# A change to a kernel

A Trainium2 kernel in raw Bass. Each change is traced through the code before it is run; then its result is given, and at the end why.

## The inputs

From the reference program:

~~~python
D_MODEL = 1024
BATCH = 1
SEQ = 512
DEPTH = 1
N_HEADS = 8
HEAD_DIM = 64
N_KV_GROUPS = 2
HEADS_PER_GROUP = N_HEADS // N_KV_GROUPS
ATTN_WIDTH = N_HEADS * HEAD_DIM
KV_WIDTH = N_KV_GROUPS * HEAD_DIM
CMP_BLOCK = 32
CMP_STRIDE = 16
CMP_HIDDEN = 128
SEL_BLOCK = 64
SEL_TOP = 16
WINDOW = 512
Q_CHUNK = 64
FORCE_BONUS = 1.0e4
NEG_INF = -1.0e30
CONV_CH = 512
CONV_WIDTH = 31
FFN_DIM = 2816
FFN_CONV_WIDTH = 3
NORM_EPS = 1e-6
IN_SIZES = (ATTN_WIDTH, KV_WIDTH, KV_WIDTH, KV_WIDTH, KV_WIDTH, KV_WIDTH, KV_WIDTH,
            3 * N_HEADS, 2 * CONV_CH, 2 * D_MODEL)
N_IN = sum(IN_SIZES)
MIX_WIDTH = D_MODEL
ATTN_HEAD_DIM = 64
ATTN_WIDTH_2 = MIX_WIDTH // 2
ATTN_HEADS = ATTN_WIDTH_2 // ATTN_HEAD_DIM
ATTN_KV_HEADS = ATTN_HEADS // 4
ATTN_KV_WIDTH = ATTN_KV_HEADS * ATTN_HEAD_DIM
WINDOW_2 = 128
ATTN_BLOCK = 128
HGRN_KEY_DIM = 128
HGRN_WIDTH = MIX_WIDTH - ATTN_WIDTH_2
HGRN_HEADS = HGRN_WIDTH // HGRN_KEY_DIM
HGRN_VAL_DIM = HGRN_WIDTH // HGRN_HEADS
N_MOD = 6
def setup_inputs(seed=0):
    out = dict(first_inputs(seed))
    for name, value in second_inputs(seed + 1).items():
        if name != "x":
            out[name + "_2"] = value
    return out
def setup_inputs(seed=0):
    import zlib
    import numpy as np
    out = dict(_drawn_inputs(seed))
    spreads = {}
    factors = {'cmp_pe_k': 8.0,
     'cmp_pe_v': 2.763,
     'conv_dw_b': 3.592,
     'conv_ln_g': 2.725,
     'conv_ln_b': 7.485,
     'ffn_dw_b': 3.975,
     'mix_norm_g_2': 4.079,
     'b_in_2': 3.925,
     'attn_sinks_2': 64.0,
     'attn_out_g_2': 23.265,
     'hgrn_lb_logits_2': 8.0,
     'hgrn_out_g_2': 7.863,
     'ffn_norm_g_2': 3.659,
     'conv_b_2': 26.377}
    for name, (base, spread) in spreads.items():
        noise = np.random.default_rng([zlib.crc32(name.encode()), seed]).standard_normal(out[name].shape)
        drawn = base * np.exp(spread * noise) if base else spread * noise
        out[name] = __import__('jax').numpy.asarray(drawn.astype(out[name].dtype))
    for name, factor in factors.items():
        out[name] = (out[name] * factor).astype(out[name].dtype)
    return out
~~~

## The kernel

This version passes the check below. Parts that the changes do not touch are left out, as marked.

~~~python
import itertools
import numpy as np
import concourse.bass as bass
from concourse import mybir
from contextlib import ExitStack
F32 = mybir.dt.float32
F32R = mybir.dt.float32r
U8 = mybir.dt.uint8
ALU = mybir.AluOpType
ACT = mybir.ActivationFunctionType
AX = mybir.AxisListType
P = 128
D = 1024
T = 512
KD = D // P
QT = T // P
HEADS = 8
DH = 64
PAIRS = HEADS // 2
CMP_BLOCK, CMP_STRIDE = 32, 16
NCMP = (T - CMP_BLOCK) // CMP_STRIDE + 1
# ... lines 22 to 70 left out
    at, where = 0, {}
# ... lines 72 to 120 left out
def build(nc, a, out):
# ... lines 122 to 125 left out
    with ctx:
        base = (nc.sbuf_base + 63) // 64 * 64
        end = nc.sbuf_usable_end
# ... lines 129 to 138 left out
        def sem(name):
            return nc.alloc_semaphore(name)
# ... lines 141 to 144 left out
        h_hi = sb("h_hi", [P, KD, T], F32R)
        msk_f = sb("msk_f", [P, DH], at=offset[0])
        yT = sb("yT", [P, KD, T], at=offset[0])
        h_lo = sb("h_lo", [P, KD, T], F32R)
        ident = sb("ident", [P, P])
# ... lines 150 to 154 left out
        hn = sb("hn", [P, 2, T])
# ... lines 156 to 164 left out
        gates = sb("gates", [P, QT, 24])
        g1 = sb("g1", [P, KD], at=late_at)
        offset[0] = late_at
        mask = sb("mask", [P, len(LEVELS), DH], U8)
# ... lines 169 to 176 left out
        w1 = [sb(f"w1_{n}", [P, CMP_BLOCK, P], at=mg_at + n * 16384) for n in range(2)]
# ... lines 178 to 186 left out
        w2 = sb("w2", [P, 2, DH])
        hc = sb("hc", [P, 3, 2, 2, 32])
# ... lines 189 to 195 left out
        blk = sb("blk", [P, 2, CMP_BLOCK, NCMP], at=sc_at + 8192)
        wg = sb("wg", [P, KD, 24], at=sc_at)
        wg_hi = sb("wg_hi", [P, KD, 24], F32R, at=sc_at + 1024)
        wg_lo = sb("wg_lo", [P, KD, 24], F32R, at=sc_at + 2048)
# ... lines 200 to 206 left out
        hbias = [[x[:, g, :] for g in range(2)] for x in (sq, hn)]
        sgt = [hn[:, n, :] for n in range(2)]
# ... lines 209 to 216 left out
        uv = hn
# ... lines 218 to 245 left out
        ps = [nc.alloc_psum_tensor(f"ps{i}", [P, 512], F32) for i in range(8)]
# ... lines 247 to 259 left out
        half_done, x_half, half_added, half_lo = sem("half_done"), sem("x_half"), sem("half_added"), sem("half_lo")
        n_lo = [sem("n_lo_even"), sem("n_lo_odd")]
        columns_summed, inverses_turned, mean_ready = sem("columns_summed"), sem("inverses_turned"), sem("mean_ready")
        sums_added = sem("sums_added")
        hid_done, hid_copied, gelu_parts, gelu_done = (
            sem("hid_done"), sem("hid_copied"), sem("gelu_parts"), sem("gelu_done"))
        cmp_kv_done, cmp_kv_copied = sem("cmp_kv_done"), sem("cmp_kv_copied")
        wg_split_hi, wg_split, gate_done, gate_ready = sem("wg_split_hi"), sem("wg_split"), sem("gate_done"), sem("gate_ready")
        sig_ready, cbias_ready = sem("sig_ready"), sem("cbias_ready")
        cqk_done, cx_ready, cexp_done, cp_ready = sem("cqk_done"), sem("cx_ready"), sem("cexp_done"), sem("cp_ready")
        hbias_ready, qk_done, scores_ready, exp_done, p_ready = (
            sem("hbias_ready"), sem("qk_done"), sem("scores_ready"), sem("exp_done"), sem("p_ready"))
        pc_turned, ps_turned, pw_turned = sem("pc_turned"), sem("ps_turned"), sem("pw_turned")
        pc_copied, ps_copied, pw_copied = sem("pc_copied"), sem("ps_copied"), sem("pw_copied")
        pv_done, o_copied = sem("pv_done"), sem("o_copied")
        tap_done, acc_added, ln_sum, ln_centred, ln_sq, ln_sqsum, ln_root, ln_norm, cv_ready, cv_hi_done, cv_lo_done = (
            sem("tap_done"), sem("acc_added"), sem("ln_sum"), sem("ln_centred"), sem("ln_sq"), sem("ln_sqsum"), sem("ln_root"),
# ... lines 277 to 300 left out
        v_turned, v_copied, hid_rows, hid_turned, sig_turned = (
            sem("v_turned"), sem("v_copied"), sem("hid_rows"), sem("hid_turned"), sem("sig_turned"))
# ... lines 303 to 315 left out
        def paired_columns(w, c0, i, u):
            return two_columns(w, [c0 + g * 256 + (i + m) * DH for m in range(2) for g in range(2)], u, DH)
        def paired_rows(w, c0, u, nk_dst=PAIRS, more=None):
            dst = raw[u % 2][:, 0:nk_dst * 256].rearrange("p (k n) -> p k n", k=nk_dst)
            got = [(dst[g * DH:(g + 1) * DH, 0:PAIRS, :],
                    w[g * 256:(g + 1) * 256, c0:c0 + 256].rearrange("(i d) n -> d i n", d=DH)) for g in range(2)]
# ... lines 322 to 405 left out
        def square2_of(q):
            k = q if q < KD else q - 2
            cols = slice(0, T) if q < 6 else COLS[q // KD]
            return k, cols, rstd[:, :] if q == 0 else hn[:, q % 2, cols]
        def square_of(q):
            k = q if q < KD else q - 4
            cols = slice(0, T) if q < 4 else COLS[q // KD]
            return k, cols, rstd[:, :] if q == 0 else (hn, sq)[k // 2 % 2][:, k % 2, cols]
        def piece_of(p):
            return p % KD, COLS[p // KD], ps[4 + p % 2][:, COLS[p // KD]]
        def normed_tile(norm, k):
            return hn[:, k % 2, :] if norm == 3 else (hn, sq)[k // 2 % 2][:, k % 2, :]
# ... lines 418 to 544 left out
        def _(sp):
# ... lines 546 to 560 left out
            sp.dma_start(w2[:, 0, :], a["cmp_k_w2"][0]).then_inc(misc_loaded, 16)
            sp.dma_start(w2[:, 1, :], a["cmp_v_w2"][0]).then_inc(misc_loaded, 16)
# ... lines 563 to 620 left out
        def _(pool):
            chain = [0]
            def link(ins):
                chain[0] += 1
                ins.then_inc(pool_chain, 1)
                pool.wait_ge(pool_chain, chain[0])
# ... lines 627 to 643 left out
            pool.affine_select(out=cvalid[:, :, :], in_=cvalid[:, :, :], compare_op=ALU.is_ge, fill=0.0,
                               base=1 - CMP_BLOCK, pattern=cpat, channel_multiplier=1).then_inc(consts, 1)
# ... lines 646 to 655 left out
            def norm_lo(norm, ks=range(1, KD, 2)):
                for k in ks:
                    pool.wait_ge(n_hi, HN_BASE[norm] + k + 1)
                    pool.tensor_tensor(h_lo[:, k, :], normed_tile(norm, k), h_hi[:, k, :].bitcast(F32),
# ... lines 660 to 684 left out
        def _(act):
            chain = [0]
            def link(ins):
                chain[0] += 1
                ins.then_inc(act_chain, 1)
                act.wait_ge(act_chain, chain[0])
            def hi(s):
# ... lines 692 to 699 left out
                act.activation(w_hi[s % 4][:, 0:nk, :], part[:, :, s % 2 * P:(s % 2 + 1) * P],
                               ACT.Copy).then_inc(hi_done, 1)
            def evac(s, dst, func=ACT.Copy, src=None, **kw):
# ... lines 703 to 729 left out
            def half_piece_hi(b, n, shift):
                k, cols, src = piece_of(n)
                act.wait_ge(normed, HALF_HN[b] + n + 1)
                if shift is None:
                    act.activation(h_hi[:, k, cols], src, ACT.Copy).then_inc(n_hi, 1)
                else:
                    act.activation(h_hi[:, k, cols], src, ACT.Identity, bias=shift(k)).then_inc(n_hi, 1)
# ... lines 737 to 765 left out
            def norm_hi(norm):
                for k in range(KD):
                    act.wait_ge(normed, HN_BASE[norm] + k + 1)
                    act.activation(h_hi[:, k, :], normed_tile(norm, k), ACT.Copy).then_inc(n_hi, 1)
# ... lines 770 to 772 left out
            for t in range(QT):
                act.wait_ge(x_loaded[t], 16)
                unused = (hn[:, :, :], sq[:, :, :], mg[:, 0:2, :], mg[:, 2:4, :])[t]
# ... lines 776 to 784 left out
            for k in range(4, KD):
                act.wait_ge(x_turned, k + 1)
                act.activation(xT[:, k, :], ps[k][:, :], ACT.Copy).then_inc(x_copied[1], 1)
# ... lines 788 to 792 left out
            act.activation(nq_bias[:, :], col("bq", 0, PAIRS), ACT.Copy, scale=-SCALE).then_inc(cond_ready, 1)
# ... lines 794 to 796 left out
            for h in range(HEADS):
                g, i = divmod(h, PAIRS)
                dst = cbias[:, g * 16:(g + 1) * 16, :].rearrange("p (t i) n -> p t i n", i=PAIRS)[:, :, i, :]
                act.activation(dst, cdist[:, :, :], ACT.Copy, scale=SLOPES[h]).then_inc(cbias_ready, 1)
            act.wait_ge(wg_loaded, 16)
            act.activation(wg_hi[:, :, :], wg[:, :, :], ACT.Copy).then_inc(wg_split_hi, 1)
            for n in range(2):
                act.wait_ge(n_lo[n], KD // 2)
            for s in range(S_U, S_CMP):
                if s:
                    hi(s + 4)
                if s % 4 >= 2:
# ... lines 809 to 812 left out
                    act.activation(sgt[j % 2], ps[BANK[s]][:, :], ACT.Sigmoid).then_inc(freed["act"], 1)
            for s in range(S_CMP, S_K):
                hi(s + 4)
            for s in range(S_K, S_Q):
                hi(s + 4)
                evac(s, kT[:, s - S_K, :] if s < S_V else sq[:, s - S_V, :])
            act.wait_ge(gate_done, 1)
            act.wait_ge(freed["dve"], FREED[S_U + 4][1])
            act.activation(hn[0:24, 0, :], ps[5][0:24, :], ACT.Sigmoid).then_inc(gate_ready, 1)
            for n in range(2):
                act.wait_ge(v_turned, n + 1)
                act.activation(vN[:, n, :, :].rearrange("p t n -> p (t n)"), ps[BANK[S_V + n]][:, :],
                               ACT.Copy).then_inc(v_copied, 1)
            def attention_hi(i):
                act.activation(att_hi[:, i, :], qT[:, i, :], ACT.Copy).then_inc(att_hi_done, 1)
            def head_bias(i):
                if i >= 2:
# ... lines 830 to 833 left out
                for g in range(2):
                    act.activation(hbias[i % 2][g], dist[:, :], ACT.Copy, scale=SLOPES[i + 4 * g]).then_inc(hbias_ready, 1)
# ... lines 836 to 838 left out
                    x = sc[:, j % 2, g, 0:(ITEMS1[j][1] + 1) * P]
                    act.activation(x, x, ACT.Exp, scale=-1.0, bias=stat[:, 2 * (j % 2) + g:2 * (j % 2) + g + 1],
                                   accum_out=stat[:, 4 + 2 * (j % 2) + g:5 + 2 * (j % 2) + g]).then_inc(exp_done, 1)
            for s in range(S_Q, S_MERGE):
                if s == S_Q + 1:
                    act.wait_ge(gelu_parts, 1)
                    act.activation(hc[:, 1, :, :, 0:NCMP], hc[:, 1, :, :, 0:NCMP], ACT.Tanh, scale=GELU_C).then_inc(gelu_done, 1)
                if s == S_Q + 2:
                    head_bias(0)
                hi(s + 4)
                evac(s, qT[:, s - S_Q, :], scale=-SCALE)
            exponentials(0)
            for c in range(2):
                act.wait_ge(cx_ready, c + 3)
                x = cp[:, c * 16:(c + 1) * 16, 0:NCMP]
                act.activation(x, x, ACT.Exp, scale=-1.0).then_inc(cexp_done, 1)
            for j in range(NI + 2):
# ... lines 856 to 861 left out
                if 1 <= j <= NI:
                    m = j - 1
                    L = (ITEMS1[m][1] + 1) * P
                    if ITEMS1[m][2]:
# ... lines 866 to 869 left out
                        act.activation(pcT[0:NCMP, :, :], ps[3][0:NCMP, 0:2 * P].rearrange("p (g n) -> p g n", g=2),
                                       ACT.Copy).then_inc(pc_copied, 1)
# ... lines 872 to 874 left out
                    act.activation(pT[:, m % 2, 0, 0:L], ps[6][:, 0:L], ACT.Copy).then_inc(ps_copied, 1)
# ... lines 876 to 892 left out
                if j >= 2 and (j - 1) % (2 * QT) == 0:
                    i = (j - 1) // (2 * QT) - 1
                    act.wait_ge(pv_done, 2 * QT * (i + 1))
                    act.activation(qT[:, i, :], ps[2][:, :], ACT.Copy).then_inc(o_copied, 1)
# ... lines 897 to 904 left out
            for c in range(CC):
# ... lines 906 to 909 left out
                act.activation(cv_hi[:, c, :], acc[:, c, :], ACT.Copy).then_inc(cv_hi_done, 1)
# ... lines 911 to 913 left out
            for s in range(S_CONV, S_OUT):
# ... lines 915 to 917 left out
                act.activation(h_hi[:, m, :], ps[BANK[s]][:, :], ACT.Copy, scale=0.5).then_inc(m_hi, 1)
            split_norm_act(0, S_UP)
            def ffn_act(s0, second):
# ... lines 921 to 923 left out
                with act.Fori(0, FT // 2) as i:
                    act.activation(scratch[:, :], eps_t[:, :], ACT.Silu)
                    for j in range(4):
# ... lines 927 to 932 left out
                        act.activation(w_hi[s % 4][:, :, :], part[:, :, s % 2 * P:(s % 2 + 1) * P],
                                       ACT.Copy).then_inc(hi_done, 1)
# ... lines 935 to 943 left out
                    for t in range(2):
                        act.wait_ge(prod_done, i * 2 + (second * FT + t + 1))
                        act.activation(g_hi[:, bass.ds(i * 2 + t, 1), :].rearrange("p a n -> p (a n)"),
                                       uv[:, t, :], ACT.Copy).then_inc(g_hi_done, 1)
# ... lines 948 to 1000 left out
            for s in range(S_FH, S_PAIRED + 1):
                if s < S_QH:
                    evac(s, hf[:, s - S_FH, :], ACT.Sigmoid, bias=col("bfh", s - S_FH))
# ... lines 1004 to 1014 left out
            def take_heads(hd):
                act.wait_ge(av_done, hd + 1)
                act.activation(hq[:, hd, :], ps[CHUNK_BANK[hd % 2]][:, :], ACT.Copy).then_inc(av_copied, 1)
# ... lines 1018 to 1022 left out
            for u in range(NS + 2):
# ... lines 1024 to 1036 left out
                for c in step_chunks(u):
                    if c >= N_SEL:
# ... lines 1039 to 1046 left out
                        act.activation(dst, src, ACT.Copy).then_inc(off_copied, 1)
# ... lines 1048 to 1054 left out
                if 1 <= u <= NS:
# ... lines 1056 to 1060 left out
                    act.activation(pT2[:, :, 0:L], ps[6][:, :].rearrange("p (g n) -> p g n", g=2)[:, :, 0:L],
                                   ACT.Copy).then_inc(t2_copied, 1)
                if u >= 2 and (u - 2) % QT == QT - 1:
                    i = (u - 2) // QT
                    act.wait_ge(pv2_done, QT * (i + 1))
                    act.activation(q2T[:, i, :], ps[2][:, :], ACT.Copy).then_inc(o2_copied, 1)
# ... lines 1067 to 1070 left out
                    act.activation((hn, sq)[i // 2][:, i % 2, :], q2T[:, i, :], ACT.Square).then_inc(n2_sq, 1)
# ... lines 1072 to 1084 left out
            def n2_part_hi(i):
                act.wait_ge(n2_norm, i + 1)
                act.activation(mixed_hi[:, i, :], q2T[:, i, :], ACT.Copy).then_inc(n2_hi, 1)
            def head_part_hi(hd):
                act.wait_ge(r_norm, hd + 1)
                act.activation(mixed_hi[:, PAIRS + hd, :], ps[HEAD_BANK[hd]][:, :], ACT.Copy).then_inc(r_hi, 1)
# ... lines 1091 to 1134 left out
        def _(dve):
            chain = [0]
            def link(ins):
                chain[0] += 1
                ins.then_inc(dve_chain, 1)
                dve.wait_ge(dve_chain, chain[0])
            def half_add(b, q):
# ... lines 1142 to 1145 left out
                dve.tensor_tensor(rstd[:, cols], src, rstd[:, cols], ALU.add).then_inc(half_added, 1)
# ... lines 1147 to 1156 left out
            def half_piece_lo(b, n, shift):
                k, cols, src = piece_of(n)
                dve.wait_ge(n_hi, HALF_HN[b] + n + 1)
                hi_part = h_hi[:, k, cols].bitcast(F32)
                if shift is None:
                    ins = dve.tensor_tensor(h_lo[:, k, cols], src, hi_part, ALU.subtract)
                else:
                    ins = dve.scalar_tensor_tensor(out=h_lo[:, k, cols], in0=src, scalar=shift(k), in1=hi_part,
                                                   op0=ALU.add, op1=ALU.subtract)
# ... lines 1166 to 1222 left out
            for k in range(KD + 2):
# ... lines 1224 to 1229 left out
                if k >= 2 and k % 2 == 0:
                    m = k - 2
                    dve.wait_ge(n_hi, HN_BASE[0] + m + 1)
                    dve.tensor_tensor(h_lo[:, m, :], normed_tile(0, m), h_hi[:, m, :].bitcast(F32),
# ... lines 1234 to 1246 left out
            link(dve.tensor_tensor(lower[:, 2, :], lower[:, 0, :], lower[:, 1, :], ALU.add))
            link(dve.reciprocal(lower[:, 2, :], lower[:, 2, :]))
            link(dve.tensor_tensor(lower[:, 2, :], lower[:, 0, :], lower[:, 2, :], ALU.mult))
            dve.tensor_scalar(lower[:, 3, :], lower[:, 2, :], -1.0, 1.0, ALU.mult, ALU.add)
            dve.wait_ge(wg_split_hi, 1)
            dve.tensor_tensor(wg_lo[:, :, :], wg[:, :, :], wg_hi[:, :, :].bitcast(F32), ALU.subtract).then_inc(wg_split, 1)
# ... lines 1253 to 1256 left out
            def taps(pair, m0, m1):
                for m in range(m0, m1):
                    for c in (2 * pair, 2 * pair + 1):
# ... lines 1260 to 1263 left out
                        if m == 0:
                            dve.wait_ge(tap_done, 2 * pair * CONV_W)
                            ins = dve.tensor_scalar(out, src, w, col("conv_dw_b", c), ALU.mult, ALU.add)
                        else:
                            dve.wait_ge(tap_done, 2 * pair * CONV_W + 2 * m + c % 2 - 1)
                            ins = dve.scalar_tensor_tensor(out=out, in0=src, scalar=w, in1=was, op0=ALU.mult, op1=ALU.add)
                        ins.then_inc(tap_done, 1)
            def row_minimum(j):
                i, t, b = ITEMS1[j]
                L = (t + 1) * P
                for g in range(2):
# ... lines 1275 to 1280 left out
                    dve.tensor_tensor_reduce(out=sc[:, j % 2, g, 0:L], in0=ps[4 + g][:, 0:L],
                                             in1=hbias[i % 2][g][:, (QT - 1 - t) * P:T], scale=1.0, scalar=3.0e38,
                                             op0=ALU.add, op1=ALU.min, accum_out=stat[:, q:q + 1])\
# ... lines 1284 to 1292 left out
            for n in range(2):
                dve.wait_ge(tile_done, S_CMP + n + 1)
                src = ps[BANK[S_CMP + n]]
                pe_v = col(("pe_k", "pe_v")[n], 0, CMP_BLOCK)
                for half in range(2):
                    b = blk[:, n, half * 16:(half + 1) * 16, :]
                    tok = src[:, half * 16:half * 16 + NCMP * CMP_STRIDE].rearrange("p (m i) -> p i m", i=CMP_STRIDE)
                    ins = dve.tensor_tensor(b, tok, pe_v[:, half * 16:(half + 1) * 16].unsqueeze(2)
                                            .to_broadcast([P, 16, NCMP]), ALU.add)
                ins.then_inc(freed["dve"], 1)
            dve.wait_ge(freed["dve"], FREED[S_U + 5][1])
# ... lines 1304 to 1315 stand in the diff
            dve.scalar_tensor_tensor(out=H(1), in0=H(1), scalar=1.0, in1=hid, op0=ALU.add, op1=ALU.mult).then_inc(gelu_parts, 1)
            dve.wait_ge(gelu_done, 1)
            dve.scalar_tensor_tensor(out=H(2), in0=H(1), scalar=1.0, in1=hid, op0=ALU.add, op1=ALU.mult).then_inc(hid_copied, 1)
            taps(1, 18, 20)
            dve.wait_ge(cmp_kv_done, 1)
            dve.tensor_scalar(kcT[:, 0:NCMP], ps[7][:, 0:NCMP], 0.5, None, ALU.mult)
            dve.tensor_scalar(vcN[0:NCMP, :], ps[7][0:NCMP, 64:64 + P], 0.5, None, ALU.mult).then_inc(cmp_kv_copied, 1)
            def compressed_scores(pairs):
                half = slice(2 * pairs, 2 * pairs + 2)
                by_head = lambda v: v.rearrange("p (t i) m -> p t i m", i=PAIRS)[:, :, half, 0:NCMP]
                for g in range(2):
                    x = by_head(cp[:, g * 16:(g + 1) * 16, :])
                    dve.wait_ge(cqk_done, 2 * pairs + g + 1)
                    link(dve.tensor_tensor(x, by_head(ps[6 + g][:, :].rearrange("p (n m) -> p n m", m=32)),
                                           by_head(cbias[:, g * 16:(g + 1) * 16, :]), ALU.add))
                    low = stat[:, 32 + 16 * g:48 + 16 * g].rearrange("p (t i) -> p t i", i=PAIRS)[:, :, half]
                    link(dve.tensor_reduce(low, x, AX.X, ALU.min))
                    dve.tensor_tensor(x, x, low.unsqueeze(3).to_broadcast([P, QT, 2, NCMP]),
                                      ALU.subtract).then_inc(cx_ready, 1)
            taps(1, 20, 24)
            dve.wait_ge(cbias_ready, HEADS)
# ... lines 1337 to 1340 left out
            def compressed_weights(g, part):
                x = cp[:, g * 16:(g + 1) * 16, 0:NCMP]
                low = stat[:, 32 + 16 * g:48 + 16 * g]
                if part:
                    for t in range(QT):
                        xt = cp[:, g * 16 + t * 4:g * 16 + t * 4 + 4, 0:NCMP]
                        v = cvalid[:, t, 0:NCMP].unsqueeze(1).to_broadcast([P, 4, NCMP])
                        ins = dve.tensor_tensor(xt, xt, v, ALU.mult)
                    ins.then_inc(cp_ready, 1)
                    return
                dve.wait_ge(cexp_done, g + 1)
                link(dve.tensor_reduce(low, x, AX.X, ALU.add))
                link(dve.reciprocal(low, low))
                dve.wait_ge(sig_ready, 1)
                gc = gates[:, :, 12 * g:12 * g + 12].rearrange("p t (i c) -> p t i c", c=3)[:, :, :, 0]
                by_tile = low.rearrange("p (t i) -> p t i", t=QT)
                link(dve.tensor_tensor(by_tile, by_tile, gc, ALU.mult))
                link(dve.tensor_tensor(x, x, low.unsqueeze(2).to_broadcast([P, 16, NCMP]), ALU.mult))
            def scaled_weights(j):
                i, t, b = ITEMS1[j]
                q = 2 * (j % 2)
                dve.wait_ge(exp_done, 2 * j + 2)
                link(dve.reciprocal(stat[:, 8 + q:10 + q], stat[:, 4 + q:6 + q]))
                for g in range(2):
                    x = sc[:, j % 2, g, 0:(t + 1) * P]
                    n = 12 * g + 3 * i + 1 + b
                    ins = dve.tensor_scalar(x, x, stat[:, 8 + q + g:9 + q + g], gates[:, t, n:n + 1], ALU.mult, ALU.mult)
                ins.then_inc(p_ready, 1)
            scaled_weights(0)
            for j in range(1, NI + 1):
                if j < NI:
                    row_minimum(j)
                if j < 5:
                    compressed_weights((j - 1) // 2, (j - 1) % 2)
                if 4 <= j and IN_PSUM[1] + j - 4 < CONV_W:
                    taps(1, IN_PSUM[1] + j - 4, IN_PSUM[1] + j - 3)
                c = j - LN_ADD + 1
                if 1 <= c < CC:
# ... lines 1379 to 1381 left out
                    dve.tensor_tensor(rstd[:, :], acc[:, 0, :] if c == 1 else rstd[:, :], acc[:, c, :],
                                      ALU.add).then_inc(acc_added, 1)
                c = j - LN_SQUARE - 1
                if 1 <= c < CC:
# ... lines 1386 to 1388 left out
                    dve.tensor_tensor(z[:, 0, 0:T], z[:, 0, 0:T], z[:, c, 0:T], ALU.add).then_inc(acc_added, 1)
# ... lines 1390 to 1397 left out
                if j in LN_MEAN:
# ... lines 1399 to 1401 left out
                    for c in range(CC):
                        dve.scalar_tensor_tensor(out=acc[:, c, cols], in0=ps[3][:, cols], scalar=-1.0 / CONV_CH,
                                                 in1=acc[:, c, cols], op0=ALU.mult, op1=ALU.add).then_inc(ln_centred, 1)
# ... lines 1405 to 1414 left out
            def gated(s, out, m):
                dve.wait_ge(freed["act"], FREED[S_MERGE + m][1])
                dve.wait_ge(tile_done, s + 1)
                return dve.scalar_tensor_tensor(out=out, in0=mg[:, m, :], scalar=1.0, in1=ps[BANK[s]][:, :],
                                                op0=ALU.add, op1=ALU.mult)
# ... lines 1420 to 1435 left out
            def merged_lo(m):
                dve.wait_ge(m_hi, m + 1)
                dve.scalar_tensor_tensor(out=h_lo[:, m, :], in0=ps[BANK[S_CONV + m]][:, :], scalar=0.5,
                                         in1=h_hi[:, m, :].bitcast(F32), op0=ALU.mult,
                                         op1=ALU.subtract).then_inc(freed["dve"], 1)
            dve.wait_ge(freed["dve"], FREED[S_CONV - 1][1])
            for m in range(KD + 1):
                if m < KD:
# ... lines 1444 to 1446 left out
                    dve.tensor_tensor(t, t, mg[:, m, :], ALU.add).then_inc(merged, 1)
                if m:
                    merged_lo(m - 1)
            def ada_reduce(n, loaded, i=None):
# ... lines 1451 to 1456 left out
                for k in range(KD):
# ... lines 1458 to 1463 left out
                    if k < KD - 1:
                        dve.scalar_tensor_tensor(out=acc, in0=src, scalar=c, in1=acc, op0=ALU.mult,
                                                 op1=ALU.add).then_inc(ada_scaled, 1)
# ... lines 1467 to 1469 left out
                    dve.scalar_tensor_tensor(out=ada_sum[buf][:, :], in0=src, scalar=c, in1=acc, op0=ALU.mult,
                                             op1=ALU.add).then_inc(ada_summed, 1)
# ... lines 1472 to 1476 left out
            split_norm(0, lambda k, cols: dve.tensor_tensor(xT[:, k, cols], ps[BANK[S_OUT + k]][:, cols], xT[:, k, cols], ALU.add),
# ... lines 1478 to 1481 left out
            def ffn_dve(s0, second):
# ... lines 1483 to 1486 left out
                with dve.Fori(0, FT // 2) as i:
                    for j in range(4):
# ... lines 1489 to 1499 left out
                        dve.scalar_tensor_tensor(out=u[:, t, 1:T], in0=src[:, 0:T - 1], scalar=col(wname, m + wide),
                                                 in1=u[:, t, 1:T], op0=ALU.mult, op1=ALU.add).then_inc(tap1_done, 1)
                        dve.wait_ge(tap1_done, n)
                        dve.scalar_tensor_tensor(out=u[:, t, 2:T], in0=src[:, 0:T - 2], scalar=col(wname, m),
                                                 in1=u[:, t, 2:T], op0=ALU.mult, op1=ALU.add).then_inc(freed["dve"], 1)
# ... lines 1505 to 1526 left out
            def residual2(n, cols):
                k = n // 6 * 2 + n % 2
                return dve.tensor_tensor(xT[:, k, cols], ps[BANK[S_DOWN + n]][:, cols], xT[:, k, cols], ALU.add)
            def add_square2(q):
# ... lines 1531 to 1537 left out
                dve.tensor_tensor(rstd[:, cols], src, rstd[:, cols], ALU.add).then_inc(sums_added, 1)
                dve.scalar_tensor_tensor(out=sq[:, 0, cols], in0=src, scalar=g, in1=sq[:, 0, cols],
                                         op0=ALU.mult, op1=ALU.add).then_inc(sums_added, 1)
# ... lines 1541 to 1563 left out
            def inverses2(half):
# ... lines 1565 to 1570 left out
                dve.scalar_tensor_tensor(out=stat[:, at + 2:at + 4], in0=with_gain, scalar=1.0 / D, in1=spare,
                                         op0=ALU.mult, op1=ALU.add).then_inc(mean_ready, 1)
# ... lines 1573 to 1604 left out
            for h in range(HG):
                dve.wait_ge(freed["act"], FREED[S_FH + h][1])
                dve.tensor_scalar(hf[:, h, :], hf[:, h, :], lower[:, 3, h:h + 1], lower[:, 2, h:h + 1],
                                  ALU.mult, ALU.add).then_inc(f_ready, 1)
                dve.wait_ge(f_ready, 2 * h + 1)
                dve.tensor_scalar(hk[:, h, :], hf[:, h, :], -1.0, 1.0, ALU.mult, ALU.add).then_inc(f_ready, 1)
# ... lines 1611 to 1681 left out
            def add_attention_square(i):
# ... lines 1683 to 1685 left out
                dve.tensor_tensor(hn[:, 0, :], hn[:, 0, :], (hn, sq)[i // 2][:, i % 2, :], ALU.add).then_inc(n2_added, 1)
            dve.wait_ge(cond_ready, 3)
            for u in range(NS):
# ... lines 1689 to 1696 left out
                for g in range(2):
                    dve.tensor_tensor_reduce(out=sc2[:, r, g, 0:L], in0=ps[4 + g][:, 0:L], in1=dist2[:, 2 * P - L:],
                                             scale=1.0, scalar=sinks[:, 1, g * PAIRS + i:g * PAIRS + i + 1],
                                             op0=ALU.add, op1=ALU.min, accum_out=stat[:, at + g:at + g + 1]).then_inc(s2_ready, 1)
# ... lines 1701 to 1747 left out
            def add_last_square(q):
# ... lines 1749 to 1752 left out
                dve.tensor_tensor(hn[:, 0, cols], sq[:, 0, cols] if q == 1 else hn[:, 0, cols], sq[:, k % 2, cols],
                                  ALU.add).then_inc(squares_added, 1)
# ... lines 1755 to 1797 left out
        def _(pe):
            def split_product(out_ap, w, wl, x, xl, first, last, **kw):
                pe.matmul(out_ap, w, x, start=first, stop=False, **kw)
                pe.matmul(out_ap, w, xl, start=False, stop=False, **kw)
                return pe.matmul(out_ap, wl, x, start=False, stop=last, **kw)
            def tile(s, x, xl, k0=0, first=True, last=True, part=(0, None), ready=None, signal=True):
# ... lines 1804 to 1809 left out
                for k in range(lo_k, hi_k):
                    if ready is not None:
                        ready(k0 + k)
                    ins = split_product(ps[BANK[s]][:, :], w_hi[s % 4][:, k, :], w_lo[s % 4][:, k, :],
# ... lines 1814 to 1816 left out
            def half_tile(b, s, half, x, xl, ready=None, read=None, between=None):
# ... lines 1818 to 1823 left out
                for k in range(KD):
# ... lines 1825 to 1828 left out
                    ins = split_product(ps[BANK[s]][:, cols], w_hi[s % 4][:, k, :], w_lo[s % 4][:, k, :],
# ... lines 1830 to 1856 left out
            def keep_warm(bank, n):
                for _ in range(n):
                    pe.matmul(ps[bank][:, 0:P], ones[:, :], ident[:, :], start=True, stop=True)
# ... lines 1860 to 1864 left out
            for t in range(QT):
                pe.wait_ge(x_loaded[t], 16)
                for k in range(KD - 2):
                    ins = pe.transpose(ps[k][:, t * P:(t + 1) * P], x_in[:, t, k * P:(k + 1) * P], ident[:, :])
                    if t == QT - 1:
                        ins.then_inc(x_turned, 1)
                if t == 1:
                    pe.wait_ge(g1_loaded, 16)
                    pe.transpose(ps[7][:, 0:KD], rows[0:KD, 0, :], ident[0:KD, 0:KD]).then_inc(first_turned, 1)
            keep_warm(6, 7)
            pe.wait_ge(inverted, 1)
            for t in range(QT):
                n = INVERSE1.start + t
                ins = pe.transpose(ps[7][:, t * P:(t + 1) * P], stat[:, n:n + 1].to_broadcast([P, P]), ident[:, :])
            ins.then_inc(first_turned, 1)
            keep_warm(6, 18)
            for k in range(KD - 2, KD):
                if k == KD - 1:
                    pe.wait_ge(normed, 1)
                for t in range(QT):
                    ins = pe.transpose(ps[k][:, t * P:(t + 1) * P], x_in[:, t, k * P:(k + 1) * P], ident[:, :])
                ins.then_inc(x_turned, 1)
            pe.wait_ge(x_copied[0], 4)
            for s in range(S_U, S_Q):
                if s == 2:
# ... lines 1890 to 1892 left out
                    for m in range(NSM):
                        ins = pe.transpose(ps[4 + m // 4][:, m % 4 * P:(m % 4 + 1) * P], rows[:, m, :], ident[:, :])
                    ins.then_inc(small_turned, 1)
                    pe.wait_ge(x_copied[1], 4)
                if s == S_CMP:
                    pe.wait_ge(small_ready, 1)
                tile(s, h_hi, h_lo, ready=normed_parts(0) if s == 0 else None)
            pe.wait_ge(wg_split, 1)
            pe.wait_ge(freed["dve"], FREED[S_CMP + 1][1])
            for k in range(KD):
                ins = split_product(ps[5][0:24, :], wg_hi[:, k, :], wg_lo[:, k, :], h_hi[:, k, :], h_lo[:, k, :],
                                    k == 0, k == KD - 1)
            ins.then_inc(gate_done, 1)
            for n in range(2):
                pe.wait_ge(freed["act"], FREED[S_V + n][1])
                for t in range(QT):
# ... lines 1909 to 1918 stand in the diff
            for t in range(QT):
                ins = pe.transpose(ps[5][:, t * 24:(t + 1) * 24], hn[0:24, 0, t * P:(t + 1) * P], ident[0:24, 0:24])
            ins.then_inc(sig_turned, 1)
            pe.wait_ge(v_copied, 2)
            def scores(j):
                i, t, b = ITEMS1[j]
                L = (t + 1) * P
                for g in range(2):
                    grp = slice(g * DH, (g + 1) * DH)
# ... lines 1928 to 1931 left out
            def compressed_scores(i):
                pe.wait_ge(freed["act"], FREED[S_Q + i][1])
                for t in range(QT):
                    n = (t * PAIRS + i) * 32
                    for g in range(2):
                        ins = pe.matmul(ps[6 + g][:, n:n + NCMP], qT[g * DH:(g + 1) * DH, i, t * P:(t + 1) * P],
                                        kcT[g * DH:(g + 1) * DH, 0:NCMP], start=True, stop=True)
                        if t == QT - 1 and i % 2:
                            ins.then_inc(cqk_done, 1)
            for s in range(S_Q, S_MERGE):
# ... lines 1942 to 1960 stand in the diff
                    pe.wait_ge(cmp_kv_copied, 1)
                    compressed_scores(0)
                    compressed_scores(1)
            pe.wait_ge(sig_ready, 1)
# ... lines 1965 to 1968 left out
            tile(S_MERGE, h_hi, h_lo, part=(0, 4))
            for j in range(1, NI + 2):
                if j < NI:
                    scores(j)
                    tile(S_MERGE + j // 2, h_hi, h_lo, part=(4 * (j % 2), 6 if j == NI - 1 else 4 * (j % 2) + 4))
                if j == NI:
                    tile(S_ATTN - 1, h_hi, h_lo, part=(6, KD))
                if j <= NI:
# ... lines 1977 to 1981 left out
                    if b:
# ... lines 1983 to 1987 left out
                        for g in range(2):
                            ins = pe.transpose(ps[3][0:NCMP, g * P:(g + 1) * P], cp[:, g * 16 + t * 4 + i, 0:NCMP], ident[:, :])
                        ins.then_inc(pc_turned, 1)
                    for g in range(2):
                        if m:
                            pe.wait_ge((ps_copied, pw_copied)[g], m)
                        for kt in range(t + 1):
                            ins = pe.transpose(ps[6 + g][:, kt * P:(kt + 1) * P], sc[:, m % 2, g, kt * P:(kt + 1) * P],
                                               ident[:, :])
                        ins.then_inc((ps_turned, pw_turned)[g], 1)
                if j >= 2:
# ... lines 1999 to 2004 left out
                    o = [ps[2][g * DH:(g + 1) * DH, t * P:(t + 1) * P] for g in range(2)]
                    if b:
                        pe.wait_ge(pc_copied, WITH_COMPRESSED.index(m) + 1)
                        for g in range(2):
                            pe.matmul(o[g], vcN[:, g * DH:(g + 1) * DH], pcT[:, g, :], start=False, stop=False)
                    for kt in range(t + 1):
                        for g in range(2):
                            ins = pe.matmul(o[g], vN[:, b, kt, g * DH:(g + 1) * DH], pT[:, m % 2, g, kt * P:(kt + 1) * P],
# ... lines 2013 to 2024 left out
            for s in range(S_ATTN, S_CONV):
                tile(s, att_hi, att_lo, ready=parts(att_lo_done) if s == S_ATTN else None)
                if s == S_ATTN + 1:
                    pe.wait_ge(ps_copied, NI)
                    pe.wait_ge(ln_root, 2)
                    for t in range(QT):
                        n = LN_INVERSE.start + t
                        ins = pe.transpose(ps[6][:, t * P:(t + 1) * P], stat[:, n:n + 1].to_broadcast([P, P]), ident[:, :])
# ... lines 2033 to 2043 left out
            into_split_norm(0, h_hi, h_lo, parts(freed["dve"], FREED[S_CONV][1] - 1), early_ada)
            def ffn_pe(s0, b):
                for half in range(2):
                    for j in range(4):
                        half_tile(b, s0 + j, half, h_hi, h_lo,
# ... lines 2049 to 2053 left out
                with pe.Fori(0, FT // 2 - 1) as i:
                    for j in range(4):
# ... lines 2056 to 2058 left out
                        for k in range(KD):
                            ins = split_product(ps[BANK[s]][:, :], w_hi[s % 4][:, k, :], w_lo[s % 4][:, k, :],
                                                h_hi[:, k, :], h_lo[:, k, :], k == 0, k == KD - 1)
# ... lines 2062 to 2066 left out
            def turn_output(half, t, ks):
                for k in ks:
                    ins = pe.transpose(ps[Y_BANK[half][t]][:, k % 4 * P:(k % 4 + 1) * P], yT[:, k, t * P:(t + 1) * P],
                                       ident[:, :])
# ... lines 2071 to 2073 left out
            def down_half(n, half, between=None):
# ... lines 2075 to 2079 left out
                for k in range(nk):
                    if between is not None and k == 4:
                        between()
                    ins = split_product(ps[BANK[s]][:, cols], w_hi[s % 4][:, k, :], w_lo[s % 4][:, k, :],
# ... lines 2084 to 2096 left out
            def turn_inverse(half, bank, at, tiles):
                pe.wait_ge(inverted, HALF_ROOT[1] + half + 1)
                for t in tiles:
                    n = INVERSE_COLS[t // 2].start + at + t % 2
                    ins = pe.transpose(ps[bank][:, t * P:(t + 1) * P], stat[:, n:n + 1].to_broadcast([P, P]), ident[:, :])
# ... lines 2102 to 2115 left out
            for half in range(2):
                for j in range(4):
                    half_tile(1, S_FH + j, half, h_hi, h_lo,
# ... lines 2119 to 2293 left out
            def first_half_sums():
                pe.wait_ge(squares_added, 7)
                last_sums(0, hn[:, 0, :], True, True).then_inc(y_sum, 1)
# ... lines 2297 to 2330 left out
~~~

## The check

Each version is built for the chip and then run in the instruction-level simulator with its race detector on. The run must end, and the outputs must be finite and agree with the reference within bounds. A version can fail by a data race, a semaphore race, a deadlock, NaN or inf, wrong values, a read of memory that it has not written, or a refusal by the build. The simulator fills memory that was never written with NaN and refuses most reads of bytes that still belong to an earlier tile.

## Change 1, to the kernel above

~~~diff
--- before.py
+++ after.py
@@ -1304,12 +1304,12 @@
             taps(1, 0, 16)
             dve.wait_ge(hid_done, 1)
             for g in range(2):
-                dve.tensor_copy(hn[0:NCMP, 1, g * 256:(g + 1) * 256], ps[6 + g][0:NCMP, 0:256]).then_inc(hid_rows, 1)
+                dve.tensor_copy(hn[0:32 + NCMP, 1, g * P:(g + 1) * P], ps[6 + g][0:32 + NCMP, 0:P]).then_inc(hid_rows, 1)
             dve.wait_ge(sig_turned, 1)
             dve.tensor_copy(gates[:, :, :].rearrange("p t n -> p (t n)"), ps[5][:, 0:QT * 24]).then_inc(sig_ready, 1)
             taps(1, 16, 18)
             dve.wait_ge(hid_turned, 1)
-            H = lambda n: hc[:, n, :, :, :].rearrange("p n g m -> p (n g) m")[:, :, 0:NCMP]
+            H = lambda n: hc[:, n, :, :, :].rearrange("p g n m -> p (g n) m")[:, :, 0:NCMP]
             hid = ps[6][:, 0:128].rearrange("p (a m) -> p a m", m=32)[:, :, 0:NCMP]
             link(dve.tensor_copy(H(0), hid))
             link(dve.scalar_tensor_tensor(out=H(1), in0=hid, scalar=0.044715, in1=H(0), op0=ALU.mult, op1=ALU.mult))
@@ -1909,10 +1909,10 @@
                     ins = pe.transpose(ps[BANK[S_V + n]][:, t * P:(t + 1) * P], sq[:, n, t * P:(t + 1) * P], ident[:, :])
                 ins.then_inc(v_turned, 1)
             pe.wait_ge(w1_loaded, 64)
-            for n in range(2):
-                for m in range(CMP_BLOCK):
+            for m in range(CMP_BLOCK):
+                for n in range(2):
                     for g in range(2):
-                        ins = pe.matmul(ps[6 + g][0:NCMP, n * P:(n + 1) * P], blk[g * DH:(g + 1) * DH, n, m, :],
+                        ins = pe.matmul(ps[6 + g][n * 32:n * 32 + NCMP, 0:P], blk[g * DH:(g + 1) * DH, n, m, :],
                                         w1[n][g * DH:(g + 1) * DH, m, :], start=m == 0, stop=m == CMP_BLOCK - 1)
             ins.then_inc(hid_done, 1)
             pe.wait_ge(gate_ready, 1)
@@ -1942,19 +1942,18 @@
                 tile(s, h_hi, h_lo)
                 if s == S_Q:
                     pe.wait_ge(hid_rows, 2)
-                    for m in range(4):
-                        g, n = divmod(m, 2)
-                        ins = pe.transpose(ps[6][:, n * 64 + g * 32:n * 64 + g * 32 + NCMP], hn[0:NCMP, 1, m * P:(m + 1) * P],
-                                           ident[0:NCMP, 0:NCMP])
+                    for g in range(2):
+                        ins = pe.transpose(ps[6][:, g * 64:g * 64 + 32 + NCMP], hn[0:32 + NCMP, 1, g * P:(g + 1) * P],
+                                           ident[0:32 + NCMP, 0:32 + NCMP])
                     ins.then_inc(hid_turned, 1)
                 if s == S_Q + 1:
                     pe.wait_ge(hid_copied, 1)
                     pe.wait_ge(misc_loaded, 48)
                     for g in range(2):
-                        pe.matmul(ps[7][g * DH:(g + 1) * DH, 0:NCMP], w2[:, 0, :], hc[:, 2, 0, g, 0:NCMP],
+                        pe.matmul(ps[7][g * DH:(g + 1) * DH, 0:NCMP], w2[:, 0, :], hc[:, 2, g, 0, 0:NCMP],
                                   start=True, stop=True)
                     for g in range(2):
-                        ins = pe.matmul(ps[7][0:NCMP, 64 + g * DH:64 + (g + 1) * DH], hc[:, 2, 1, g, 0:NCMP],
+                        ins = pe.matmul(ps[7][0:NCMP, 64 + g * DH:64 + (g + 1) * DH], hc[:, 2, g, 1, 0:NCMP],
                                         w2[:, 1, :], start=True, stop=True)
                     ins.then_inc(cmp_kv_done, 1)
                 if s == S_Q + 2:
~~~

### Trace

1. The diff, in order:
   - DVE copy `hid_rows`: reads `ps[6+g][0:63, 0:128]` instead of `[0:31, 0:256]`, and writes `hn[0:63, 1, g*128:(g+1)*128]` (NCMP = (512-32)/16+1 = 31).
   - `H`: views `hc` axes as (g n) instead of (n g).
   - PE hidden matmuls: the loop becomes m, n, g; the output moves to `ps[6+g][n*32:n*32+31, 0:128]`.
   - PE transposes: two of 63 rows each into `ps[6][:, g*64:g*64+63]`, instead of four of 31 rows.
   - The w2 matmuls index `hc[:, 2, g, 0]` and `hc[:, 2, g, 1]`.
   - `hid_done`, `hid_rows`, `hid_turned`, `hid_copied` and `cmp_kv_done` keep their counts.

2. Hidden matmuls, shapes. The stationary is `blk[g*64:g*64+64, n, m, :]`, [64, 31]; the moving operand is `w1[n][g*64:..., m, :]`, [64, 128]; the product is [31, 128]. For n=0 it lands in partitions 0..30, for n=1 in 32..62. The column tile starts are 0 and 32, both among the 0/32/64/96 that the Trainium skill's TensorE page allows, and 31 columns fit a 32-wide tile. The row tile is 0 for g=0 and 64 for g=1. Nothing here offers grounds for a refusal.

3. Does interleaving two accumulation groups in one bank destroy a partial sum? Bank 6 (g=0) receives this order: m=0 n=0 start=True on quadrant 0; m=0 n=1 start=True on quadrant 1; m=1 n=0 start=False; m=1 n=1 start=False; and so on, with m=15 the same; then m=31 with stop=True for both. The Trainium skill's PSUM page gives the zero region of a starting matmul as the 2 KiB bank times the 32-partition quadrants it writes. The start for n=1 writes partitions 32..62, quadrant 1 only, so the bits of quadrant 0 set at m=0 stay and m=1 adds. Had n stayed in the columns, as in the old code with n outer, interleaving would have clashed; the move into separate quadrants removes that. All 32 terms accumulate per group.

4. Can two row tiles write one bank at once? g=0 uses row tile 0 and only bank 6; g=1 uses row tile 64 and only bank 7. The two column tiles n=0 and n=1 of one bank share a row tile. No collision of row tiles arises.

5. Are the inputs ready under the new order? n=1 is now read at the second step instead of after 32 m steps. The waits before the loop are `pe.wait_ge(w1_loaded, 64)`, and before the gate tile `pe.wait_ge(freed["dve"], FREED[S_CMP + 1][1])`. The DVE increments `freed["dve"]` after its last `blk` write of n=0 and again after that of n=1; the waited count belongs to S_CMP+1, so both halves stand behind it. The same w1 wait stands before either n in both versions.

6. Completion. `ins` after the loops is m=31, n=1, g=1. Matmuls complete in program order, so one increment of `hid_done` covers all 128 of them. The DVE waits for 1.

7. What sits in partition 31 of banks 6 and 7? No hidden matmul writes it, yet the copy reads 0..62. Earlier, `pe.transpose(ps[k][:, t*P:(t+1)*P], ...)` for k=6 and k=7 filled all 128 partitions and all 512 columns of both banks with x. Whatever tile products used those banks afterwards also write finite values over full partitions. The banks are fixed PSUM tensors, not pool slots. So row 31 reads old finite data, written by PE before `hid_done`, and therefore ordered with the DVE read.

8. Do the moved accesses meet anyone else in quadrant 1 of banks 6 and 7? Earlier tiles in these banks are full-partition products whose evacuations read `ps[BANK[s]][:, :]`, so any order that protected rows 0..30 protects rows 32..62. The left-out lines hold the BANK table; the printed evacuations are all full-height. The columns touched shrink from 0..255 to 0..127.

9. The copy into `hn`. For g=0 columns 0..127, for g=1 columns 128..255, plane 1. The sigmoid writes `hn[0:24, 0, :]`, plane 0, disjoint. Rows 31..62 of plane 1 are new bytes: they were `sgt[1]`, written by ACT at full height and consumed before `dve.wait_ge(freed["dve"], FREED[S_U + 5][1])`. That wait stands ahead of the copy, and full-height accesses order rows 31..62 along with 0..30. The later `hbias[1]` write also takes whole planes and had to follow the old transposes of the same plane; both new transposes come before the same `hid_turned` increment.

10. Operands of the copy: both start at partition 0, 63 partitions, 128 fp32 elements, one PSUM input into SBUF. Legal for VectorE. The two increments bring `hid_rows` to 2, and PE waits for 2.

11. Transposes. The input is `hn[0:63, 1, g*128:+128]`, [63, 128]; the identity is [63, 63]; the output is [128, 63] at columns 0..62 for g=0 and 64..126 for g=1. Row 31 becomes column 31 or 95. Does it pollute its neighbours? If evaluated as a product, the finite value times an identity zero adds nothing, and step 7 shows that the value is finite. Each output fits the bank, and the DVE reads of banks 6 and 7 are over by `hid_rows` = 2.

12. Index mapping. Row n*32+m of group g arrives at column g*64+n*32+m. `hid` splits 128 columns into a = 0..3 of 32, so a = 2g+n, m = 0..30. Columns 31, 63, 95 and 127 are excluded, so the unwritten columns 63 and 127 and the stale 31 and 95 are never consumed. `H` flattens `hc[:, n, g', n', m]` with a = 2g'+n', which makes axis 2 the group and axis 3 k/v. Example: g=1, n=0 is a=2, column 64 onwards, stored in `hc[:, ., 1, 0, :]`.

13. Consumers. The tanh on `hc[:, 1, :, :, 0:NCMP]` is symmetric in both axes. K matmul: `w2[:, 0]` with `hc[:, 2, g, 0]`, output partitions g*64, k of group g. V: `hc[:, 2, g, 1]` with `w2[:, 1]`, v of group g. At g=0, n=1 the source is a=1, columns 32..62, which came from partitions 32..62 of bank 6: v, group 0. At g=1, n=1 it is a=3, columns 96..126, from bank 7. No other printed line indexes `hc`.

14. Weighing. No wait was removed, every count matches, and the layout swap is carried through all printed readers. The riskiest new access is the read of PSUM partition 31, closed by the full-partition x transposes into `ps[6]` and `ps[7]`; next is the interleaved start flag, closed by the per-quadrant zero region. The residual doubt is in the left-out lines. The forecast is that the version passes.

Verdict before the run: it passes the check (chance of passing: 91 in 100).

### Result

The version passed the check. It also gave the right result on a Trainium2 chip.

## Why change 1 passed

A near version was refused by the build:

~~~text
AssertionError: scalar_tensor_tensor: in0 lowers to [[512, 128], [32, 2], [64, 2], [1, 31]], which has 3 free dimensions of more than one element; the compiler back end takes at most two besides the partition dimension (contiguous dimensions merge: slice or rearrange the operand so that they do, or issue one scalar_tensor_tensor per outer index) (the compiler back end: "ScalarTensorTensor instruction requires 2D or 3D inputs")
  line 2333, in kernel: build(nc, aps, out)
  line 1136, in build: @block.vector
  line 1320, in _: link(dve.scalar_tensor_tensor(out=H(1), in0=hid, scalar=0.044715, in1=H(0), op0=ALU.mult, op1=ALU.mult))
~~~

From that version to this one (the hunks that bear on the fault; 7 others are left out):

~~~diff
--- before.py
+++ after.py
@@ -1309,12 +1307,9 @@
                 dve.tensor_copy(hn[0:32 + NCMP, 1, g * P:(g + 1) * P], ps[6 + g][0:32 + NCMP, 0:P]).then_inc(hid_rows, 1)
             dve.wait_ge(sig_turned, 1)
-            products = ps[5][:, 0:QT * 96].rearrange("p (t n) -> p t n", t=QT)
-            link(dve.tensor_copy(gates[:, :, :], products[:, :, 0:24]))
-            link(dve.tensor_tensor(gates[:, :, :], products[:, :, 32:56], gates[:, :, :], ALU.add))
-            dve.tensor_tensor(gates[:, :, :], products[:, :, 64:88], gates[:, :, :], ALU.add).then_inc(gates_added, 1)
+            dve.tensor_copy(gates[:, :, :].rearrange("p t n -> p (t n)"), ps[5][:, 0:QT * 24]).then_inc(sig_ready, 1)
             taps(1, 16, 18)
             dve.wait_ge(hid_turned, 1)
-            H = lambda n: hc[:, n, :, :, 0:NCMP]
-            hid = ps[6][:, 0:128].rearrange("p (g n m) -> p n g m", g=2, n=2)[:, :, :, 0:NCMP]
+            H = lambda n: hc[:, n, :, :, :].rearrange("p g n m -> p (g n) m")[:, :, 0:NCMP]
+            hid = ps[6][:, 0:128].rearrange("p (a m) -> p a m", m=32)[:, :, 0:NCMP]
             link(dve.tensor_copy(H(0), hid))
             link(dve.scalar_tensor_tensor(out=H(1), in0=hid, scalar=0.044715, in1=H(0), op0=ALU.mult, op1=ALU.mult))
@@ -1956,8 +1951,8 @@
                     pe.wait_ge(misc_loaded, 48)
                     for g in range(2):
-                        pe.matmul(ps[7][g * DH:(g + 1) * DH, 0:NCMP], w2[:, 0, :], hc[:, 2, 0, g, 0:NCMP],
+                        pe.matmul(ps[7][g * DH:(g + 1) * DH, 0:NCMP], w2[:, 0, :], hc[:, 2, g, 0, 0:NCMP],
                                   start=True, stop=True)
                     for g in range(2):
-                        ins = pe.matmul(ps[7][0:NCMP, 64 + g * DH:64 + (g + 1) * DH], hc[:, 2, 1, g, 0:NCMP],
+                        ins = pe.matmul(ps[7][0:NCMP, 64 + g * DH:64 + (g + 1) * DH], hc[:, 2, g, 1, 0:NCMP],
                                         w2[:, 1, :], start=True, stop=True)
                     ins.then_inc(cmp_kv_done, 1)
~~~

The easiest place to break was the GELU view of the transposed rows. Each transpose writes `ps[6][:, g * 64:g * 64 + 32 + NCMP]`, so part n of group g starts at column 64g+32n. The near version kept `hc` in (n, g) order and read PSUM with `rearrange("p (g n m) -> p n g m", g=2, n=2)`. The message shows the result for `in0`: steps 32, 64 and 1 with counts 2, 2 and 31. The first two cannot merge in that order, and its `scalar_tensor_tensor` takes at most two free dimensions. That limit comes from the message.

Here `hid` is `rearrange("p (a m) -> p a m", m=32)`, with a = 2g+n: four blocks of step 32 and 31 elements, two free dimensions. `H` flattens `hc` as (g n) in the same order, and the w2 matmuls read `hc[:, 2, g, 0, ...]` and `hc[:, 2, g, 1, ...]`, so k and v still reach their own weights. The kernel before the change was mergeable too: its transposes wrote `n * 64 + g * 32`, matching (n g).

The interleaved groups hold because n=0 and n=1 lie in different quadrants. The Trainium skill's PSUM page limits a starting matmul's clear to the bank and the quadrants written.

The trace in hindsight. Step 3 decides the accumulation: the start for n=1 writes partitions 32..62 and leaves the bits of 0..30 alone. Steps 12 and 13 carry the layout through to both w2 products; recounted, a = 2g+n and columns 64g+32n agree. The trace never counted the free dimensions of `hid` for `scalar_tensor_tensor`, the rule that refused the near version; step 10 tested only the copy into `hn`. Step 8 rested on the left-out BANK table, and step 9 on left-out readers of `sgt` and the left-out place of the second head's bias. The pass settles those doubts for the simulator, and the chip gave the right result.

To carry over. When a change reorders the axes of a view feeding `scalar_tensor_tensor`, write out each operand's steps and counts, and check that adjacent dimensions merge to at most two free ones. Then follow the new axis order to every consumer.
